# A change to a kernel

A Trainium2 kernel in Tile. Each change is traced through the code before it is run; then its result is given, and at the end why.

## The inputs

From the reference program:

~~~python
D_MODEL = 1024
BATCH = 1
SEQ = 256
DEPTH = 1
CHUNK = 64
N_META = 16
BLOCK = math.gcd(N_META, CHUNK)
N_MIXERS = 2
N_LAYERS_A = (DEPTH + N_MIXERS - 1) // N_MIXERS
N_LAYERS_B = DEPTH // N_MIXERS
EPS = 1e-6
D_FF = 2816
A_HEADS = 8
A_DK = D_MODEL // 2 // A_HEADS
A_DV = D_MODEL // A_HEADS
A_CONV = 4
A_QK = A_HEADS * A_DK
A_V = A_HEADS * A_DV
A_COLS = 2 * A_QK + 2 * A_V + 2 * A_HEADS
B_HEADS = 8
B_DK = 128
B_DV = D_MODEL // B_HEADS
B_F = B_HEADS * B_DK
B_I = B_HEADS * B_DV
B_COLS = 2 * B_F + 2 * B_I
DEPTH_2 = 2
N_A_LAYERS = DEPTH_2 // 2
N_B_LAYERS = DEPTH_2 - N_A_LAYERS
NEG_INF = -1e30
GDN_QK_HEADS = 8
GDN_V_HEADS = 16
GDN_HEAD_DIM = 128
GDN_QK_DIM = GDN_QK_HEADS * GDN_HEAD_DIM
GDN_V_DIM = GDN_V_HEADS * GDN_HEAD_DIM
GDN_CONV_DIM = 2 * GDN_QK_DIM + GDN_V_DIM
GDN_IN_DIM = GDN_CONV_DIM + GDN_V_DIM + 2 * GDN_V_HEADS
GDN_CONV_WIDTH = 4
GDN_CHUNK = 64
SWA_Q_HEADS = 16
SWA_KV_HEADS = 4
SWA_GROUP = SWA_Q_HEADS // SWA_KV_HEADS
SWA_WINDOW = 128
def setup_inputs(seed=0):
    out = dict(first_inputs(seed))
    for name, value in second_inputs(seed + 1).items():
        if name != "x":
            out[name + "_2"] = value
    return out
def setup_inputs(seed=0):
    import zlib
    import numpy as np
    out = dict(_drawn_inputs(seed))
    spreads = {}
    factors = {'a_conv_b': 3.451,
     'a_norm_w_2': 4.205,
     'a_out_norm_w_2': 6.774,
     'kv_norm_w_2': 8.0,
     'b_norm_w_2': 8.0,
     'b_sinks_2': 197.091,
     'ffn_norm_w_2': 4.184,
     'ffn_conv_b_2': 4.063,
     'final_norm_w_2': 22.533,
     'rel_bias_table_2': 3.201}
    for name, (base, spread) in spreads.items():
        noise = np.random.default_rng([zlib.crc32(name.encode()), seed]).standard_normal(out[name].shape)
        drawn = base * np.exp(spread * noise) if base else spread * noise
        out[name] = jnp.asarray(drawn.astype(out[name].dtype))
    for name, factor in factors.items():
        out[name] = (out[name] * factor).astype(out[name].dtype)
    return out
~~~

## The kernel

This version passes the check below. Parts that the changes do not touch are left out, as marked.

~~~python
import math
from contextlib import ExitStack, contextmanager
import numpy as np
import concourse.bass as bass
import concourse.tile as tile
from concourse import mybir
from concourse._compat import with_exitstack
F32 = mybir.dt.float32
F32R = mybir.dt.float32r
I32 = mybir.dt.int32
AF = mybir.ActivationFunctionType
ALU = mybir.AluOpType
AX = mybir.AxisListType
PSUM = bass.MemoryType.PSUM
DRAM = bass.MemoryType.DRAM
D = 1024
KD = 8
NM = 16
SEQ = 256
TT = NM + SEQ
KF = 22
EPS = 1e-6
NEG = -1e30
G_COL = 0
AC_W = 96
AC_B = AC_W + 32
GC_W = AC_B + 8
FC_W = GC_W + 128
FC_B = FC_W + 2 * 132
WO_C = FC_B + 88
NCOL = WO_C + 1
LOOK = 3
K_ID = 0
K_TRI = 128
K_ML = 256
K_GD = 512
K_LV = 640
NKC = K_LV + 64
class Weave:
    def __init__(self, pe):
        self.pe, self.now = pe, 0.0
        self.done, self.fillers, self.chains, self.active, self.delayed = set(), [], [], [], []
    def mark(self, *name):
        self.done.add(name)
    def later(self, gen, lat):
        self.delayed.append([self.now + lat, gen])
    def step(self):
        while self.fillers:
            try:
                r = next(self.fillers[0])
            except StopIteration:
                self.fillers.pop(0)
                return True
            if r is None:
                self.now += self.pe
                return True
            return False
        return False
    def advance(self, c, pool):
        try:
            cost, lat = next(c[1])
            self.now += cost
            c[0] = self.now + lat
        except StopIteration:
            pool.remove(c)
    def need(self, name):
        while name not in self.done:
            ready = [c for c in self.delayed if c[0] <= self.now]
            if ready:
                self.advance(ready[0], self.delayed)
            elif not self.step():
                self.now = min(c[0] for c in self.delayed)
    def run(self, conc):
        while self.chains or self.active or self.delayed or self.fillers:
            for c in list(self.chains):
                if len(self.active) < conc and all(d in self.done for d in c[0]):
                    self.active.append([self.now, c[1]])
                    self.chains.remove(c)
            pick = None
            for pool in (self.delayed, self.active):
                for c in pool:
                    if pick is None and c[0] <= self.now:
                        pick = (c, pool)
            if pick is not None:
                self.advance(*pick)
            elif not self.step():
                wait = [c[0] for c in self.delayed + self.active]
                self.now = min(wait) if wait else self.now
@with_exitstack
def stack_kernel(ctx, tc, w, xt, cols, rows, gw, baw, rel, kc, kb, out, dbg=None, stop=None):
    nc = tc.nc
    V, S, P_, T_ = nc.vector, nc.scalar, nc.gpsimd, nc.tensor
    const = ctx.enter_context(tc.tile_pool(name="const", bufs=1))
    wraw = ctx.enter_context(tc.tile_pool(name="wraw", bufs=4))
    wspl = ctx.enter_context(tc.tile_pool(name="wspl", bufs=5))
    act_p = ctx.enter_context(tc.tile_pool(name="act", bufs=1))
    wk = ctx.enter_context(tc.tile_pool(name="wk", bufs=2))
    sm = ctx.enter_context(tc.tile_pool(name="sm", bufs=2))
    pp = ctx.enter_context(tc.tile_pool(name="pp", bufs=1, space=PSUM))
    rot = [0]
    def ps_mm(tag=None):
        if tag is None:
            rot[0] += 1
            tag = "st" if rot[0] % 3 == 0 else "mm"
        return pp.tile([128, 512], F32, name=tag, tag=tag, bufs=2 if tag == "st" else 4)
    def ps_ax():
        return pp.tile([128, 512], F32, name="ax", tag="ax", bufs=2)
    state = {"next": 0, "half": {}, "extra": None, "end": 0}
    NH = 2 * w.shape[0]
    def in_extra(u):
        return state["extra"] is not None and u < state["end"] and u % 8 in (1, 4, 7)
    def load_half(u, raw=None):
        if raw is None:
            raw = wraw.tile([128, 1024], F32, name="raw", tag="raw")
            nc.sync.dma_start(out=raw, in_=w[u // 2, :, (u % 2) * 1024:(u % 2) * 1024 + 1024])
        pool = state["extra"] if in_extra(u) else wspl
        hi = pool.tile([128, 1024], F32R, name="whi", tag="whi")
        lo = pool.tile([128, 1024], F32R, name="wlo", tag="wlo")
# ... lines 119 to 125 left out
    def more_weights(first, tiles):
        with tc.tile_pool(name="wx", bufs=3) as pool:
            state["extra"], state["end"] = pool, (first + tiles) // 8
            yield
            state["extra"] = None
    def ahead(cur, want):
        while state["next"] < NH and state["next"] <= want:
            u = state["next"]
            extra = in_extra(u)
            live = [v for v in range(cur, u) if state["half"][v][2] is (state["extra"] if extra else wspl)]
            if u > cur and len(live) >= (3 if extra else 5):
                break
            load_half(u)
            state["next"] += 1
    def wtile(base, i):
        t = base + i
        hf = t // 8
        ahead(hf, hf + LOOK)
        hi, lo, _ = state["half"][hf]
        c = (t % 8) * 128
        return hi[:, c:c + 128], lo[:, c:c + 128]
    h = act_p.tile([128, KD, TT], F32, name="h")
    xh = act_p.tile([128, KD, TT], F32R, name="xh")
    xl = act_p.tile([128, KD, TT], F32R, name="xl")
    colt = const.tile([128, NCOL], F32, name="colt")
    kct = const.tile([128, NKC], F32, name="kct")
    rowt = const.tile([128, 64], F32, name="rowt")
    nc.sync.dma_start(out=h[:, 0:2, :], in_=xt[:, 0:2, :])
    nc.scalar.dma_start(out=colt[:, 0:96], in_=cols[:, 0:96])
    raw0 = wraw.tile([128, 1024], F32, name="raw", tag="raw")
# ... lines 156 to 164 left out
    ones = const.tile([128, 128], F32, name="ones")
    V.memset(ones, 1.0)
    epsc = const.tile([128, 2], F32, name="epsc")
    V.memset(epsc[:, 0:1], EPS)
    V.memset(epsc[:, 1:2], 4.0 * EPS)
    dm0 = const.tile([128, 1], F32, name="dm0")
    S.activation(out=dm0, in_=epsc[:, 0:1], func=AF.Silu)
    def after(first, then):
        tc.add_manual_dep(then.ins, first.ins.name,
                          mybir.DependencyInfo(mybir.DependencyClass.NoSync, mybir.DependencyReason.DATA),
                          reason="order")
    lastsilu = [None]
    background = []
    def gcol(i, k):
        return colt[:, G_COL + i * 8 + k:G_COL + i * 8 + k + 1]
    def mm3(ps, wt, x, first, last):
        hi, lo = wt
        xhh, xll = x
        T_.matmul(ps, hi, xhh, start=first, stop=False)
        T_.matmul(ps, hi, xll, start=False, stop=False)
        T_.matmul(ps, lo, xhh, start=False, stop=last)
    def proj_m(base, m, kt, rhs, T, tag=None):
        ps = ps_mm(tag)[:, :T]
        for k in range(kt):
            mm3(ps, wtile(base, m * kt + k), rhs(k), k == 0, k == kt - 1)
        return ps
    def proj(base, nm, kt, rhs, T, evac, group=0, mid=None):
        m = 0
        if group:
            pss = [ps_mm()[:, :T] for _ in range(group)]
            for k in range(kt):
                xhh, xll = rhs(k)
                wts = [wtile(base, k * group + j) for j in range(group)]
                for j in range(group):
                    T_.matmul(pss[j], wts[j][0], xhh, start=(k == 0), stop=False)
                for j in range(group):
                    T_.matmul(pss[j], wts[j][1], xhh, start=False, stop=False)
                for j in range(group):
                    T_.matmul(pss[j], wts[j][0], xll, start=False, stop=(k == kt - 1))
            if mid is not None:
                mid()
            for j in range(group):
                evac(j, pss[j])
            m = group
        for m in range(m, nm):
            evac(m, proj_m(base, m, kt, rhs, T))
    def rsqrt_dve(v, n, pool):
        y = pool.tile([128, n], F32, name="rq_y")
        t = pool.tile([128, n], F32, name="rq_t")
# ... lines 214 to 223 left out
    class Norm:
        def __init__(self, T, pe=False):
            self.T = T
            self.pe = [ps_ax(), ps_ax()] if pe else None
            self.acc = wk.tile([128, TT], F32, name="acc", tag="acc", bufs=2)
            self.n = 0
        def add(self, src, warm=True):
            a = self.acc[:, :self.T]
            if self.pe is not None:
                sq = wk.tile([128, TT], F32, name="sq", tag="sq", bufs=3)
                S.activation(out=sq[:, :self.T], in_=src, func=AF.Square)
                for i in range(2):
                    T_.matmul(self.pe[i][:, 0:1], sq[:, i * 128:i * 128 + 128], ones[:, 0:1],
                              start=self.n == 0, stop=self.n == KD - 1)
                a = sq
            elif self.n == 0:
                S.activation(out=a, in_=src, func=AF.Square)
            else:
                sq = wk.tile([128, TT], F32, name="sq", tag="sq", bufs=3)
                S.activation(out=sq[:, :self.T], in_=src, func=AF.Square)
                if self.n < KD - 1:
                    V.tensor_tensor(out=a, in0=a, in1=sq[:, :self.T], op=ALU.add)
                else:
                    self.last = sq
            self.n += 1
            if self.n == 4 and warm:
                d = sm.tile([128, 1], F32, name="dmy", tag="dmy")
                S.activation(out=d, in_=a[:, 0:1], func=AF.Sqrt)
        def finish(self, half=False, act=True):
            T = self.T
# ... lines 254 to 256 left out
            sd = sm.tile([128, 3], F32, name="sd", tag="sd")
            if self.pe is not None:
                for i in range(n):
                    V.tensor_scalar(out=sd[:, i:i + 1], in0=self.pe[i][:, 0:1], scalar1=c / D, scalar2=c * EPS,
# ... lines 261 to 272 left out
            if act:
                S.activation(out=sd[:, :n], in_=sd[:, :n], func=AF.Sqrt)
                rt = sm.tile([128, 3], F32, name="rt", tag="rt", bufs=3)
# ... lines 276 to 283 left out
            rb = wk.tile([128, TT], F32, name="rb", tag="rb", bufs=2)
            S.copy(rb[:, :T], pb[:, :T])
            self.pb = pb
            return rt, rb
    def prep(k, gi, t0):
        hk = h[:, k, t0:]
        S.activation(out=xh[:, k, t0:], in_=hk, func=AF.Identity, scale=gcol(gi, k))
        V.scalar_tensor_tensor(out=xl[:, k, t0:], in0=hk, scalar=gcol(gi, k),
                               in1=xh[:, k, t0:].bitcast(F32), op0=ALU.mult, op1=ALU.subtract)
    def prep_full(k, gi, t0, rb):
        hk = h[:, k, t0:]
        T = TT - t0
        xn = wk.tile([128, TT], F32, name="xn", tag="sq", bufs=3)
        V.scalar_tensor_tensor(out=xn[:, :T], in0=hk, scalar=gcol(gi, k), in1=rb[:, :T],
                               op0=ALU.mult, op1=ALU.mult)
        S.copy(xh[:, k, t0:], xn[:, :T])
        V.tensor_tensor(out=xl[:, k, t0:], in0=xn[:, :T], in1=xh[:, k, t0:].bitcast(F32), op=ALU.subtract)
    def rescale(gi, t0, rb):
        for k in range(KD):
            prep_full(k, gi, t0, rb)
    def xrhs(t0):
        return lambda k: (xh[:, k, t0:], xl[:, k, t0:])
    def split(dh, dl, src):
        S.copy(dh, src)
        V.tensor_tensor(out=dl, in0=src, in1=dh.bitcast(F32), op=ALU.subtract)
    def done(name):
        if dbg is not None and name in dbg:
            nc.sync.dma_start(out=dbg[name], in_=h)
        return stop == name
    def down(base, kt, rhs, T, t0, post, fin, group=0):
        if post is None:
            def evac(m, ps):
                V.tensor_tensor(out=h[:, m, t0:], in0=ps, in1=h[:, m, t0:], op=ALU.add)
                fin(m)
            proj(base, KD, kt, rhs, T, evac, group)
            return
        gi, half = post
        nrm = Norm(T)
        with tc.tile_pool(name="yg", bufs=1) as yp:
            yg = yp.tile([128, KD, TT], F32, name="yg")
            def evac(m, ps):
                nrm.add(ps)
                S.activation(out=yg[:, m, :T], in_=ps, func=AF.Identity, scale=gcol(gi, m))
            proj(base, KD, kt, rhs, T, evac, group)
            _, rb = nrm.finish(half)
            for m in range(KD):
                t = wk.tile([128, TT], F32, name="t1", tag="t1", bufs=2)
# ... lines 331 to 333 left out
    def ffn(base, T, t0, rb, conv, post, fin, group=4, gi=None):
        with tc.tile_pool(name="hid", bufs=1) as hp, more_weights(base, 66 * KD):
            hh = hp.tile([128, KF, T], F32R, name="hh")
            hl = hp.tile([128, KF, T], F32R, name="hl")
            pend = {}
            def evac(m, ps):
# ... lines 340 to 342 left out
                t = wk.tile([128, TT], F32, name="fu", tag=f"fu{m % 2}", bufs=3 - m % 2)[:, :T]
                if conv is None:
                    V.tensor_tensor(out=t, in0=ps, in1=rb[:, :T], op=ALU.mult)
                else:
                    c = j + KF * (m % 2)
                    wc = lambda tap: colt[:, FC_W + conv * 132 + tap * 44 + c:FC_W + conv * 132 + tap * 44 + c + 1]
                    if m < group:
                        zr = wk.tile([128, TT], F32, name="zr", tag="sq", bufs=3)[:, :T]
# ... lines 351 to 360 left out
                else:
                    s = pend.pop(j)
                    V.tensor_tensor(out=t, in0=s, in1=t, op=ALU.mult)
                    split(hh[:, j, :], hl[:, j, :], t)
            proj(base, 2 * KF, KD, xrhs(t0), T, evac, group=group, mid=None if gi is None else lambda: rescale(gi, t0, rb))
            down(base + 2 * KF * KD, KF, lambda k: (hh[:, k, :], hl[:, k, :]), T, t0, post, fin, 2)
    base = 0
# ... lines 368 to 382 left out
    def fin(m):
        prep(m, 2, 0)
        if m == KD - 1:
            for k in range(KD):
                n1.add(h[:, k, :])
    ffn(base, TT, 0, rb, None, (1, True), fin, group=0)
    base += 66 * KD
    _, rb = n1.finish()
    if done("ffn1"):
        return
    def lnsig(x, n, pool, dep=None):
        a = pool.tile([128, n], F32, name="lg_a")
        V.scalar_tensor_tensor(out=a, in0=x, scalar=-1.0, in1=x, op0=ALU.mult, op1=ALU.max)
        e = pool.tile([128, n], F32, name="lg_e")
        ins = S.activation(out=e, in_=a, func=AF.Exp, scale=-1.0)
        if dep is not None:
            after(dep, ins)
        V.tensor_scalar(out=a, in0=e, scalar1=2.0, scalar2=None, op0=ALU.add)
        V.reciprocal(a, a)
        y = pool.tile([128, n], F32, name="lg_y")
# ... lines 403 to 410 left out
    def fin(m):
        prep(m, 4, NM)
        if m == KD - 1:
            for k in range(KD):
                n2.add(h[:, k, NM:])
    with tc.tile_pool(name="ml", bufs=1) as mp, tc.tile_pool(name="mw", bufs=2) as mq, more_weights(base, 32 * KD):
        qk = mp.tile([128, 8, TT], F32, name="qk")
        va = mp.tile([128, 3, 8, 130], F32, name="va")
        hh = mp.tile([128, 8, SEQ], F32R, name="mhh")
        hl = mp.tile([128, 8, SEQ], F32R, name="mhl")
        P_.memset(va[:, :, :, 128:130], 1.0)
        gwt = mp.tile([128, KD, 16], F32, name="gwt")
        nc.gpsimd.dma_start(out=gwt, in_=gw)
        gwh = mp.tile([128, KD, 16], F32R, name="gwh")
        gwl = mp.tile([128, KD, 16], F32R, name="gwl")
        split(gwh, gwl, gwt)
        def ev_qk(m, ps):
            c = (4, 5, 6, 7, 0, 1, 2, 3)[m]
            zr = wk.tile([128, TT], F32, name="zr", tag="fu0", bufs=3)
            V.tensor_tensor(out=zr, in0=ps, in1=rb, op=ALU.mult)
            wc = lambda tap: colt[:, AC_W + tap * 8 + c:AC_W + tap * 8 + c + 1]
            y = wk.tile([128, TT], F32, name="cy", tag="fu1", bufs=2)
            S.activation(out=y, in_=zr, func=AF.Identity, scale=wc(3), bias=colt[:, AC_B + c:AC_B + c + 1])
            for d in (1, 2, 3):
                V.scalar_tensor_tensor(out=y[:, d:], in0=zr[:, :TT - d], scalar=wc(3 - d), in1=y[:, d:],
                                       op0=ALU.mult, op1=ALU.add)
            lastsilu[0] = S.activation(out=qk[:, c, :], in_=y, func=AF.Silu)
        def ev_v(m, ps):
            vr = wk.tile([128, TT], F32, name="vr", tag="fu0", bufs=3)
            V.tensor_tensor(out=vr, in0=ps, in1=rb, op=ALU.mult)
            pt = ps_ax()
            T_.transpose(pt[:, 0:128], vr[:, NM:NM + 128], ident)
            T_.transpose(pt[:, 128:256], vr[:, NM + 128:], ident)
            T_.transpose(pt[:16, 256:384], vr[:, 0:NM], ident)
            S.copy(va[:, 1:3, m, 0:128], pt[:, 0:256].rearrange("p (a b) -> p a b", a=2))
            S.copy(va[:16, 0, m, 0:128], pt[:16, 256:384])
        proj(base, 4, KD, xrhs(0), TT, ev_v, group=4)
        def vp(m):
            ev_v(m, proj_m(base, vpos[m], KD, xrhs(0), TT))
        def kqp(m):
            ev_qk(m, proj_m(base, kqpos[m], KD, xrhs(0), TT))
# ... lines 452 to 454 left out
        g_sb = mp.tile([128, 3, 16], F32, name="g_sb")
# ... lines 456 to 458 left out
        gr = mp.tile([16, TT], F32, name="gr")
        V.tensor_tensor(out=gr, in0=psg[:16, :TT], in1=rb[:16, :], op=ALU.mult)
        kqp(0)
        vp(4)
        pgt = ps_ax()
        for i, (o, n) in enumerate(((0, 128), (NM, 128), (NM + 128, 128))):
# ... lines 465 to 467 left out
        fx = mp.tile([128, 24], F32, name="fx")
        V.tensor_copy(fx.rearrange("p (a b) -> p a b", a=3), g_sb[:, :, 8:16])
        lg = lnsig(fx, 24, mp)
        lf = mp.tile([128, 3, 8], F32, name="lf")
# ... lines 472 to 474 left out
        kqp(1)
        vp(5)
        psf = ps_ax()
        T_.matmul(psf[:16, 0:8], tri[:16, :16], lf[:16, 0, :], start=True, stop=True)
# ... lines 479 to 483 left out
        F_ = mp.tile([128, 2, 8], F32, name="F_")
        V.tensor_copy(F_, psf[:, 8:24].rearrange("p (a b) -> p a b", a=2))
        G_ = mp.tile([128, 3, 8], F32, name="G_")
# ... lines 487 to 490 left out
        kqp(2)
        vp(6)
        pst = ps_ax()
        T_.transpose(pst[:8, 0:16], G_[:16, 0, :], ident[:16, :16])
        T_.transpose(pst[:8, 16:144], G_[:, 1, :], ident)
        T_.transpose(pst[:8, 144:272], G_[:, 2, :], ident)
        gt = mp.tile([8, TT], F32, name="gt")
        V.tensor_copy(gt, pst[:8, :TT])
        mt = mp.tile([8, TT], F32, name="mt")
        V.tensor_tensor_scan(out=mt, data0=gt, data1=gt, initial=0.0, op0=ALU.max, op1=ALU.max)
        kqp(3)
        vp(7)
        psm = ps_ax()
        for i in range(2):
            T_.transpose(psm[:, i * 8:i * 8 + 8], mt[:, NM + i * 128:NM + i * 128 + 128], ident[:8, :8])
        M_ = mp.tile([128, 2, 8], F32, name="M_")
        V.tensor_copy(M_, psm[:, 0:16].rearrange("p (a b) -> p a b", a=2))
        wms, wxs, pns, ogs = {}, {}, {}, {}
        def exp_after(ins):
            after(lastsilu[0], ins)
        def sc(hd):
# ... lines 512 to 519 left out
            wx = mq.tile([128, 384], F32, name="wx", tag="wx", bufs=3)
# ... lines 521 to 525 left out
            wm = mq.tile([16, 256], F32, name="wm", tag="wm", bufs=3)
# ... lines 527 to 533 left out
        def num(hd):
# ... lines 535 to 542 left out
            dn = sm.tile([128, 2], F32, name="dn", tag="dn")
# ... lines 544 to 547 left out
            hb = mq.tile([128, 2, 128], F32, name="hb", tag="hb")
# ... lines 549 to 551 left out
        def fin_head(hd):
            hb = pns.pop(hd)
            pt = ps_ax()
            for i in range(2):
                T_.transpose(pt[:, i * 128:i * 128 + 128], hb[:, i, :], ident)
            y = mq.tile([128, 256], F32, name="my", tag="my")
            V.scalar_tensor_tensor(out=y, in0=ogs.pop(hd), scalar=1.0, in1=pt[:, 0:256], op0=ALU.add, op1=ALU.mult)
            split(hh[:, hd, :], hl[:, hd, :], y)
        def ogp(m):
            ps = proj_m(base, ogpos[m], KD, xrhs(NM), SEQ)
            t = wk.tile([128, TT], F32, name="ot", tag="fu0", bufs=3)
            V.tensor_tensor(out=t[:, :SEQ], in0=ps, in1=rb[:, NM:], op=ALU.mult)
            og = mq.tile([128, SEQ], F32, name="og", tag="og", bufs=6)
            S.activation(out=og, in_=t[:, :SEQ], func=AF.Tanh, scale=0.5)
            ogs[m] = og
# ... lines 567 to 569 left out
        em = mp.tile([128, 2, 8], F32, name="em")
# ... lines 571 to 586 left out
        base += 8 * KD
    if done("ml"):
        return
    _, rb = n2.finish()
    gdr = ctx.enter_context(tc.tile_pool(name="gdr", bufs=1, space=DRAM))
    ud = [gdr.tile([128, 16, 128], F32, name=f"ud{i}") for i in range(2)]
    xyd = [gdr.tile([128, 16, 256], F32, name=f"xyd{i}") for i in range(2)]
    def zero(i, j):
        nc.gpsimd.dma_start(out=xyd[i][:, 2 * j:2 * j + 2, :].rearrange("p a (b c) -> p (a b) c", c=128),
                            in_=ml_mask[:, 128:256].unsqueeze(1).to_broadcast([128, 4, 128]))
    background[:] = [lambda i=i, j=j: zero(i, j) for i in range(2) for j in range(8)]
    n3 = []
    def fin(m):
        prep(m, 6, NM)
        if m == 0:
            n3.append(Norm(SEQ, True))
        n3[0].add(h[:, m, NM:])
    ffn(base, SEQ, NM, rb, None, (5, True), fin)
    base += 66 * KD
    if done("ffn2"):
        return
    _, rb = n3[0].finish()
    n4 = Norm(SEQ)
    with tc.tile_pool(name="gd", bufs=1) as gp, tc.tile_pool(name="gw", bufs=2) as gq:
        def unit():
            return gp.tile([128, SEQ], F32, name="u1k", tag="u1k", bufs=54)
        def unit_r():
            return gp.tile([128, SEQ], F32R, name="u1k", tag="u1k", bufs=54)
        Vn = gp.tile([128, 2, 16, 128], F32, name="Vn")
        bat = unit()
        nc.gpsimd.dma_start(out=bat, in_=baw.rearrange("p a b -> p (a b)"))
        bah, bal = unit_r(), unit_r()
        split(bah, bal, bat)
        bah = bah.rearrange("p (a b) -> p a b", a=KD)
        bal = bal.rearrange("p (a b) -> p a b", a=KD)
        r16 = [gp.tile([128, 4, 128], F32, name=f"R16_{i}") for i in range(3)]
        for r in r16:
            P_.memset(r, 0.0)
        pss = ps_mm("mm")
        qT, kT = {}, {}
        def conv4(c, ps, scaled=True):
            if not scaled:
                zr = wk.tile([128, TT], F32, name="zr", tag="sq", bufs=3)[:, :SEQ]
                V.tensor_tensor(out=zr, in0=ps, in1=rb[:, :SEQ], op=ALU.mult)
                ps = zr
            wc = lambda tap: colt[:, GC_W + tap * 32 + c:GC_W + tap * 32 + c + 1]
            y = wk.tile([128, TT], F32, name="gy", tag="fu0", bufs=3)[:, :SEQ]
            S.activation(out=y, in_=ps, func=AF.Copy, scale=wc(3))
            for d in (1, 2, 3):
                V.scalar_tensor_tensor(out=y[:, d:], in0=ps[:, :SEQ - d], scalar=wc(3 - d), in1=y[:, d:],
                                       op0=ALU.mult, op1=ALU.add)
            return y
        fill = Weave(pe=0.32)
        def ev_qk(m, ps):
            y = conv4((m + 8) % 16, ps, m >= 4)
            dst = unit()
            (kT if m < 8 else qT)[m % 8] = dst
            lastsilu[0] = S.activation(out=dst, in_=y, func=AF.Silu)
            fill.later(sumsq(m, dst), 4.0 + (6.0 + 2.0 * m if m < 4 else 2.0))
        def sumsq(m, src):
            sq = wk.tile([128, TT], F32, name="sq", tag="sq", bufs=3)
            S.activation(out=sq[:, :SEQ], in_=src, func=AF.Square)
            yield 0.0, 2.0
            for i in range(2):
                T_.matmul(pss[:, i * 16 + m:i * 16 + m + 1], sq[:, i * 128:i * 128 + 128], ones[:, 0:1],
                          start=True, stop=True)
            fill.mark("q", m)
            yield 0.43, 0.0
        def qkp(m):
            ps = ps_mm()[:, :SEQ]
            for k in range(KD):
                mm3(ps, wtile(base, m * KD + k), xrhs(NM)(k), k == 0, k == KD - 1)
                yield
            ev_qk(m, ps)
        def vp(m):
            ps = ps_mm(None if m < 8 else "st")[:, :SEQ]
            b0 = base + (128 + m * KD if m < 8 else 192 + (2 + m) * KD)
            for k in range(KD):
                mm3(ps, wtile(b0, k), xrhs(NM)(k), k == 0, k == KD - 1)
                yield
            y = conv4(16 + m, ps)
            if m < 8:
                lastsilu[0] = S.activation(out=y, in_=y, func=AF.Silu)
            else:
                t = wk.tile([128, TT], F32, name="vs", tag="fu1", bufs=2)[:, :SEQ]
                S.activation(out=t, in_=y, func=AF.Tanh, scale=0.5)
                V.scalar_tensor_tensor(out=y, in0=t, scalar=1.0, in1=y, op0=ALU.add, op1=ALU.mult)
            if m == 7:
                fill.mark("v7")
            fill.later(vt(m, y), 4.5)
        def vt(m, y):
            while ("n",) not in fill.done:
                yield 0.0, 0.5
            pt = ps_ax()
            for i in range(2):
                T_.transpose(pt[:, i * 128:i * 128 + 128], y[:, i * 128:i * 128 + 128], ident)
            for i in range(2):
                S.activation(out=Vn[:, i, m, :], in_=pt[:, i * 128:i * 128 + 128], func=AF.Copy,
                             scale=(nk if m < 8 else nkh)[:, i, m // 2:m // 2 + 1])
            fill.mark("v", m)
            yield 0.43, 0.0
        bar = gp.tile([32, SEQ], F32, name="bar")
        bab = gp.tile([128, 2, 32], F32, name="bab")
        def gates():
            psb = ps_ax()
            for k in range(KD):
                mm3(psb[:32, :SEQ], (bah[:, k, :], bal[:, k, :]), xrhs(NM)(k), k == 0, k == KD - 1)
            S.copy(bar, psb[:32, :SEQ])
            yield 2.6, 2.0
            pbt = ps_ax()
            for i in range(2):
                T_.transpose(pbt[:, i * 32:i * 32 + 32], bar[:, i * 128:i * 128 + 128], ident[:32, :32])
            V.tensor_copy(bab, pbt[:, 0:64].rearrange("p (a b) -> p a b", a=2))
            yield 0.2, 0.0
            fill.mark("b")
        ssk = gp.tile([128, 2, 8], F32, name="ssk")
        nq2 = gp.tile([128, 2, 8], F32, name="nq2")
        nk = gp.tile([128, 2, 8], F32, name="nk")
        nkh = gp.tile([128, 2, 8], F32, name="nkh")
        rk2 = gp.tile([128, 2, 8], F32, name="rk2")
        ax_ = gp.tile([128, 2, 16], F32, name="ax_")
        ea = gp.tile([128, 16], F32, name="ea")
        gg = gp.tile([128, 2, 16], F32, name="gg")
        bt = gp.tile([128, 2, 16], F32, name="bt")
        cc = gp.tile([128, 2, 16], F32, name="cc")
        cn = gp.tile([128, 2, 16], F32, name="cn")
        gc = gp.tile([128, 2, 16], F32, name="gc")
        gx = gp.tile([128, 16], F32, name="gx")
        def ex(*args, **kw):
            after(lastsilu[0], S.activation(*args, **kw))
        def norms():
            psv = pss[:, 0:32].rearrange("p (a b) -> p a b", a=2)
            V.tensor_scalar(out=ssk, in0=psv[:, :, 0:8], scalar1=EPS, scalar2=None, op0=ALU.add)
            V.tensor_scalar(out=nq2, in0=psv[:, :, 8:16], scalar1=EPS, scalar2=4.0 * 128.0 * EPS,
                            op0=ALU.add, op1=ALU.mult)
            sskf = ssk.rearrange("p a b -> p (a b)")
            rk = rsqrt_dve(sskf, 16, gp)
            V.tensor_tensor(out=nk.rearrange("p a b -> p (a b)"), in0=sskf, in1=rk, op=ALU.mult)
            V.tensor_scalar(out=nkh, in0=nk, scalar1=0.5, scalar2=None, op0=ALU.mult)
            V.reciprocal(rk2.rearrange("p a b -> p (a b)"), sskf)
            fill.mark("n")
            yield 0.0, 0.0
        def gates2():
            V.tensor_tensor(out=ax_, in0=bab[:, :, 16:32],
                            in1=rowt[:, 16:32].unsqueeze(1).to_broadcast([128, 2, 16]), op=ALU.add)
            axf = ax_.rearrange("p a b -> p (a b)")
            lg = lnsig(axf, 32, gp, lastsilu[0])
            V.tensor_scalar(out=axf, in0=axf, scalar1=0.0, scalar2=None, op0=ALU.max)
            V.scalar_tensor_tensor(out=axf, in0=lg, scalar=2.0, in1=axf, op0=ALU.mult, op1=ALU.add)
            ex(out=ea, in_=rowt[:, 32:48], func=AF.Exp)
            V.scalar_tensor_tensor(out=gg, in0=ax_, scalar=-1.0, in1=ea.unsqueeze(1).to_broadcast([128, 2, 16]),
                                   op0=ALU.mult, op1=ALU.mult)
            ex(out=bt, in_=bab[:, :, 0:16], func=AF.Exp, scale=-1.0)
            btf = bt.rearrange("p a b -> p (a b)")
            V.tensor_scalar(out=btf, in0=btf, scalar1=1.0, scalar2=None, op0=ALU.add)
            V.reciprocal(btf, btf)
            for i in range(2):
                V.tensor_tensor(out=cc[:, i, :].rearrange("p (a b) -> p a b", b=2),
                                in0=bt[:, i, :].rearrange("p (a b) -> p a b", b=2),
                                in1=rk2[:, i, :].unsqueeze(2).to_broadcast([128, 8, 2]), op=ALU.mult)
            V.tensor_scalar(out=cn, in0=cc, scalar1=-1.0, scalar2=None, op0=ALU.mult)
            yield 0.0, 7.0
            pgc = ps_ax()
            for i in range(2):
                T_.matmul(pgc[:, i * 16:i * 16 + 16], tri, gg[:, i, :], start=True, stop=True)
            T_.matmul(pgc[:, 32:48], ones, gg[:, 0, :], start=True, stop=True)
            V.tensor_copy(gc, pgc[:, 0:32].rearrange("p (a b) -> p a b", a=2))
            V.tensor_tensor(out=gx, in0=pgc[:, 32:48], in1=gc[:, 0, :], op=ALU.subtract)
            yield 0.3, 2.5
            fill.mark("g")
        N21, A, zs, hhs, hls = {}, {}, {}, {}, {}
        def diag(t, n):
            return [bass.AP(tensor=t.tensor, offset=t.offset + (256 * 8 * n + n) * a,
                            ap=[[8 * n, 16], [128 * n, 16], [1, n]]) for a in range(8)]
        def zp(m):
            ps = ps_mm("st")[:, :SEQ]
            b0 = base + 192 + (m if m < 10 else m + 8) * KD
            for k in range(KD):
                mm3(ps, wtile(b0, k), xrhs(NM)(k), k == 0, k == KD - 1)
                yield
            t = wk.tile([128, TT], F32, name="zt", tag="fu1", bufs=2)[:, :SEQ]
            S.activation(out=t, in_=ps, func=AF.Tanh, scale=0.5)
            z = unit()
            V.scalar_tensor_tensor(out=z, in0=t, scalar=1.0, in1=ps, op0=ALU.add, op1=ALU.mult)
            zs[m] = z
            fill.mark("z", m)
        def stage1(q8):
            kt, qt = kT.pop(q8), qT.pop(q8)
# ... lines 775 to 781 left out
            for j in range(2):
# ... lines 783 to 787 left out
                dc = gq.tile([128, 384], F32, name="dc", tag="dc", bufs=2)
# ... lines 789 to 806 left out
        def front(hf):
            for q8 in range(4 * hf, 4 * hf + 4):
                yield from stage1(q8)
            fill.mark("s", hf)
        def invert(hf):
            B = gp.tile([128, 16, 16], F32, name="B", tag="B", bufs=1)
            for a, src in enumerate(diag(ud[hf], 16)):
                (nc.gpsimd if a % 2 else nc.sync).dma_start(out=B[16 * a:16 * a + 16], in_=src)
            Z = gp.tile([128, 16, 16, 2], F32, name="Zs", tag="Zs", bufs=1)
            X, Y = Z[:, :, :, 0], Z[:, :, :, 1]
            P_.memset(Z, 0.0)
            P_.memset(Z.rearrange("p a b t -> p (a b t)")[:, 0:512:34], 1.0)
            yield 0.0, 9.0
            for i in range(1, 16):
                t = gp.tile([128, 15, 15], F32, name="tmp", tag="tmp", bufs=1)
                V.tensor_tensor(out=t[:, 0:i, 0:i], in0=X[:, 0:i, 0:i].rearrange("p k j -> p j k"),
                                in1=B[:, 0:i, i].unsqueeze(1).to_broadcast([128, i, i]), op=ALU.mult)
                V.reduce_sum(out=X[:, i, 0:i], in_=t[:, 0:i, 0:i], axis=AX.X)
                yield 0.0, 0.6
            S.copy(Y, X.rearrange("p i j -> p j i"))
            for a, dst in enumerate(diag(xyd[hf], 32)):
                (nc.gpsimd if a % 2 else nc.sync).dma_start(out=dst, in_=Z[16 * a:16 * a + 16].rearrange("p a b t -> p a (b t)"))
            yield 0.0, 6.0
            fill.mark("i", hf)
        def levels(q8):
            u = [unit(), unit()]
            for j in range(2):
                c0 = 4 * (q8 % 4) + 2 * j
                nc.sync.dma_start(out=u[j], in_=ud[q8 // 4][:, c0:c0 + 2, :])
            XY = gq.tile([128, 4, 256], F32, name="XY", tag="XY", bufs=3)
            g0 = 4 * (q8 % 4)
            nc.sync.dma_start(out=XY, in_=xyd[q8 // 4][:, g0:g0 + 4, :])
            xyv = XY.rearrange("p g (c t) -> p g c t", t=2)
            xyh = XY.rearrange("p g (b h n t) -> p g b h n t", h=2, n=16, t=2)
            X, Y = xyv[:, :, :, 0], xyv[:, :, :, 1]
            yield 0.0, 3.0
            R = r16[q8 % 3]
            def us(g, r0, nr, c0, ncl):
                return u[g // 2][r0:r0 + nr, (g % 2) * 128 + c0:(g % 2) * 128 + c0 + ncl]
            Rh = R.rearrange("p g (b h n) -> p g b h n", h=2, n=16)
            def pv(t):
                return t.rearrange("p (g b n) -> p g b n", g=4, n=16)
            pr = ps_mm("mm")
            for g in range(4):
                T_.matmul(pr[:, g * 64:g * 64 + 64], us(g, 0, 128, 0, 128), xyh[:, g, :, 0, :, 0], start=True, stop=True)
# ... lines 852 to 855 left out
            px = ps_mm("mm")
            for g in range(4):
                T_.matmul(px[:, g * 64:g * 64 + 64], R[:, g, :], xyh[:, g, :, 1, :, 1], start=True, stop=True)
            for g in range(4):
                T_.matmul(px[:, 256 + g * 64:256 + g * 64 + 64], Y[:, g], Rh[:, g, :, 0, :], start=True, stop=True)
            for h_, t_, c in ((0, 0, 256), (1, 1, 0)):
                V.tensor_tensor(out=xyh[:, :, :, h_, :, t_], in0=xyh[:, :, :, h_, :, t_], in1=pv(px[:, c:c + 256]),
                                op=ALU.add)
            yield 1.7, 1.3
            r32 = gq.tile([128, 4, 32], F32, name="r32", tag="r32", bufs=3)
            pr = ps_mm("mm")
            for b in (0, 64):
                for g in range(4):
                    T_.matmul(pr[b + 32:b + 64, g * 32:g * 32 + 32], us(g, b, 32, b + 32, 32), X[b:b + 32, g, b:b + 32],
                              start=True, stop=True)
            for b in (32, 96):
                S.copy(r32[b:b + 32], pr[b:b + 32, 0:128].rearrange("p (g n) -> p g n", g=4))
# ... lines 873 to 886 left out
            r64 = gq.tile([128, 4, 64], F32, name="r64", tag="r64", bufs=3)
# ... lines 888 to 898 left out
        def solve(q8, Y):
            n21 = N21.pop(q8)
            pcs = [unit(), unit()]
            pc = [pcs[g // 2][:, (g % 2) * 128:(g % 2) * 128 + 128] for g in range(4)]
            fill.need(("v", 2 * q8))
            fill.need(("v", 2 * q8 + 1))
            pw = ps_mm("mm")
            for j in range(2):
# ... lines 907 to 926 left out
        def outp(q8, pc):
            aa = A.pop(q8)
            po = ps_mm("mm")
            ss = sm.tile([128, 4], F32, name="ss", tag="ss")
# ... lines 931 to 941 left out
            rv = sm.tile([128, 4], F32, name="rv", tag="rv")
# ... lines 943 to 953 left out
            for j in range(2):
                vh = 2 * q8 + j
                fill.need(("z", vh))
                y = gq.tile([128, 256], F32, name="gyo", tag="gyo", bufs=1)
                V.scalar_tensor_tensor(out=y, in0=pt[:, j * 256:j * 256 + 256], scalar=colt[:, WO_C:WO_C + 1],
                                       in1=zs.pop(vh), op0=ALU.mult, op1=ALU.mult)
                hhs[vh], hls[vh] = unit_r(), unit_r()
                split(hhs[vh], hls[vh], y)
            yield 0.85, 1.5
            fill.mark("h", q8)
        base_o = base + 48 * KD
        def op_first():
            pss = [ps_mm("st")[:, :SEQ], ps_mm("st")[:, :SEQ], ps_ax()[:, :SEQ], ps_ax()[:, :SEQ]]
            for k in range(16):
                while ("h", k // 2) not in fill.done:
                    yield ("h", k // 2)
                for j in range(4):
                    mm3(pss[j], wtile(base_o, 4 * k + j), (hhs[k], hls[k]), k == 0, k == 15)
                    yield
            for j in range(4):
                ev_o(j, pss[j])
        def ev_o(m, ps):
            V.tensor_tensor(out=h[:, m, NM:], in0=ps, in1=h[:, m, NM:], op=ALU.add)
            prep(m, 9, NM)
            n4.add(h[:, m, NM:])
        proj(base, 4, KD, xrhs(NM), SEQ, ev_qk, group=4, mid=lambda: rescale(6, NM, rb))
        fill.fillers = [qkp(m) for m in range(4, 16)] + [vp(m) for m in range(8)] + [zp(m) for m in range(10)]
        fill.fillers += [vp(m) for m in range(8, 16)] + [zp(m) for m in range(10, 16)] + [op_first()]
        fill.chains = [([("q", 4)], gates()), ([("q", m) for m in range(16)], norms()), ([("v7",), ("b",)], gates2()),
                       ([("g",)], front(0)), ([("s", 0)], invert(0)), ([("s", 0)], front(1)),
                       ([("s", 1), ("i", 0)], invert(1))]
        fill.chains += [([("i", q8 // 4)] + ([("h", q8 - 3)] if q8 > 2 else []), levels(q8)) for q8 in range(8)]
        fill.run(5)
        for m in range(4, KD):
            ev_o(m, proj_m(base_o, m, 16, lambda k: (hhs[k], hls[k]), SEQ))
        base += 64 * KD
    if done("gdn"):
        return
    _, rb = n4.finish()
    n5 = Norm(SEQ)
    def fin(m):
        prep(m, 7, NM)
        n5.add(h[:, m, NM:])
    bctx = ctx.enter_context(ExitStack())
    bp = bctx.enter_context(tc.tile_pool(name="bias", bufs=1))
    relt = bp.tile([32, 16], F32, name="relt")
    kbt = bp.tile([33, 384], F32, name="kbt")
    msk = bp.tile([16, 384], F32, name="msk")
    bv = bp.tile([16, 384], F32, name="bv")
    Tb = bp.tile([128, 16, 256], F32, name="Tb")
    bvd = gdr.tile([16, 16, 384], F32, name="bvd")
    def bias_in():
        nc.gpsimd.dma_start(out=relt, in_=rel)
        nc.gpsimd.dma_start(out=kbt, in_=kb)
        nc.gpsimd.dma_start(out=msk, in_=bass.AP(tensor=kb.tensor, offset=kb.offset + 32 * 384, ap=[[0, 16], [1, 384]]))
    def bias_rows():
        pb = ps_ax()
        T_.matmul(pb[:16, 0:384], relt, kbt[:32, :], start=True, stop=True)
        V.tensor_tensor(out=bv, in0=pb[:16, 0:384], in1=msk, op=ALU.add)
        nc.gpsimd.dma_start(out=bvd.rearrange("q h x -> h q x"), in_=bv.unsqueeze(1).to_broadcast([16, 16, 384]))
    def bias_tile(a):
        nc.gpsimd.dma_start(out=Tb[16 * a:16 * a + 16], in_=bass.AP(
            tensor=bvd.tensor, offset=bvd.offset + 127 - 16 * a, ap=[[16 * 384 - 1, 16], [384, 16], [1, 256]]))
    background[:] = [bias_in, lambda: None, bias_rows, lambda: None] + [lambda a=a: bias_tile(a) for a in range(8)]
    ffn(base, SEQ, NM, rb, 0, None, fin, gi=9)
    base += 66 * KD
    if done("ffn3"):
        return
    rt, rb = n5.finish()
    n6 = Norm(SEQ)
    def fin(m):
        prep(m, 10, NM)
        n6.add(h[:, m, NM:])
    with more_weights(base, 20 * KD), tc.tile_pool(name="at", bufs=1) as ap_, tc.tile_pool(name="aw", bufs=2) as aq:
        kk = ap_.tile([128, 2, SEQ], F32, name="kk")
        vt = ap_.tile([128, 2, 256], F32, name="vt")
        hh = ap_.tile([128, 8, SEQ], F32R, name="ahh")
        hl = ap_.tile([128, 8, SEQ], F32R, name="ahl")
        def ev_kv(m, ps):
            if m < 2:
                V.tensor_tensor(out=kk[:, m, :], in0=ps, in1=rb[:, :SEQ], op=ALU.mult)
            else:
                t = wk.tile([128, TT], F32, name="vtt", tag="fu0", bufs=3)[:, :SEQ]
                S.copy(t, ps)
                pt = ps_ax()
                for i in range(2):
                    T_.transpose(pt[:, i * 128:i * 128 + 128], t[:, i * 128:i * 128 + 128], ident)
                for i in range(2):
                    S.activation(out=vt[:, i, (m - 2) * 128:(m - 2) * 128 + 128], in_=pt[:, i * 128:i * 128 + 128],
                                 func=AF.Copy, scale=rt[:, i:i + 1])
        proj(base, 4, KD, xrhs(NM), SEQ, ev_kv, group=4)
# ... lines 1045 to 1048 left out
        def qp(m):
            ps = proj_m(base, m, KD, xrhs(NM), SEQ)
            qt = aq.tile([128, SEQ], F32, name="qt", tag="qt", bufs=2)
            V.tensor_tensor(out=qt, in0=ps, in1=rb[:, :SEQ], op=ALU.mult)
            qts[m] = qt
        def hq_of(m, hf):
            return (m if m < 4 else m + 4) + 4 * hf
        def sco(m):
            qt = qts.pop(m)
            h0 = hq_of(m, 0)
            mx = sm.tile([128, 2, 2], F32, name="mx", tag="mx")
            ss = []
            for hf in range(2):
# ... lines 1062 to 1068 left out
                s = aq.tile([128, 384], F32, name="s", tag="s", bufs=4)
# ... lines 1070 to 1076 left out
            nm = sm.tile([128, 2, 2], F32, name="nm", tag="nm")
            dn = sm.tile([128, 2, 2], F32, name="adn", tag="adn", bufs=3)
            es = sm.tile([128, 2, 2], F32, name="es", tag="es")
# ... lines 1080 to 1093 left out
        def pv(m):
            ss, dn = pts.pop(m)
            pTs = []
            for hf in range(2):
                pt = ps_ax()
                for i in range(3):
                    T_.transpose(pt[:, i * 128:i * 128 + 128], ss[hf][:, i * 128:i * 128 + 128], ident)
                pT = aq.tile([128, 384], F32, name="pT", tag="pT", bufs=3)
                S.copy(pT, pt[:, 0:384])
                pTs.append(pT)
            po = ps_mm()
            for hf in range(2):
                kv = hq_of(m, hf) // 4
                v0 = vt[:, 0, kv * 64:kv * 64 + 64]
                v1 = vt[:, 1, kv * 64:kv * 64 + 64]
                pT = pTs[hf]
                o0 = hf * 64
                T_.matmul(po[:, o0:o0 + 64], pT[:, 0:128], v0, start=True, stop=True)
                T_.matmul(po[:, 128 + o0:128 + o0 + 64], pT[:, 128:256], v0, start=True, stop=False)
                T_.matmul(po[:, 128 + o0:128 + o0 + 64], pT[:, 256:384], v1, start=False, stop=True)
            on = aq.tile([128, 256], F32, name="on", tag="on", bufs=2)
            V.tensor_tensor(out=on.rearrange("p (n f d) -> p n f d", n=2, f=2),
                            in0=po[:, 0:256].rearrange("p (n f d) -> p n f d", n=2, f=2),
                            in1=dn.rearrange("p f n -> p n f").unsqueeze(3).to_broadcast([128, 2, 2, 64]),
                            op=ALU.mult)
            px = ps_ax()
            for i in range(2):
                T_.transpose(px[:, i * 128:i * 128 + 128], on[:, i * 128:i * 128 + 128], ident)
            S.copy(hh[:, m, :], px[:, 0:256])
            V.tensor_tensor(out=hl[:, m, :], in0=px[:, 0:256], in1=hh[:, m, :].bitcast(F32), op=ALU.subtract)
# ... lines 1124 to 1135 left out
    bctx.close()
    if done("attn"):
        return
    _, rb = n6.finish()
    n7 = Norm(SEQ)
    ffn(base, SEQ, NM, rb, 1, None, lambda m: n7.add(h[:, m, NM:]), gi=10)
    base += 66 * KD
    if done("ffn4"):
        return
    _, rb = n7.finish()
    for k in range(KD):
        o = wk.tile([128, TT], F32, name="o", tag="sq", bufs=3)[:, :SEQ]
        V.scalar_tensor_tensor(out=o, in0=h[:, k, NM:], scalar=gcol(11, k), in1=rb[:, :SEQ],
                               op0=ALU.mult, op1=ALU.mult)
        nc.sync.dma_start(out=out[:, k, :], in_=o)
def _tiles(wm, order, group=0):
    k, m = wm.shape
    t = wm.reshape(k // 128, 128, m // 128, 128).transpose(2, 0, 1, 3)[order]
    return np.concatenate([t[:group].transpose(1, 0, 2, 3).reshape(-1, 128, 128), t[group:].reshape(-1, 128, 128)])
def _buckets():
    n = np.arange(128)
    nf = np.maximum(n, 1).astype(np.float32)
    large = 16 + (np.log(nf / np.float32(16)) / np.float32(math.log(8.0)) * np.float32(16)).astype(np.int32)
    return np.where(n < 16, n, np.minimum(large, 31))
def layout(inputs):
# ... lines 1161 to 1164 left out
    d8 = list(range(8))
    parts = []
    wi, wo_, ai = f("ffn_w_in")[0], f("ffn_w_out")[0], f("a_w_in")[0]
    up, dn = f("ffn_w_up_2"), f("ffn_w_down_2")
    gi = f("a_w_in_2")[0]
    parts += [_tiles(wi[0], ff), _tiles(wo_[0], d8, 2)]
    parts += [_tiles(ai[:, :3072], [8, 9, 10, 11, 4, 12, 5, 13, 6, 14, 7, 15, 0, 16, 1, 17, 2, 18, 3, 19, 20, 21, 22, 23], 4),
              _tiles(f("a_w_out")[0], d8, 4)]
    parts += [_tiles(wi[1], ff, 4), _tiles(wo_[1], d8, 2)]
    parts += [_tiles(gi[:, :6144], [*range(8, 16), *range(8), *range(16, 24), *range(32, 42), *range(24, 32), *range(42, 48)], 4),
              _tiles(f("a_w_out_2")[0], d8, 4)]
    parts += [_tiles(up[0], ff, 4), _tiles(dn[0], d8, 2)]
    hp = [hh for j in range(4) for hh in (j, 4 + j)] + [hh for j in range(4) for hh in (8 + j, 12 + j)]
    wq = f("b_w_q_2")[0].reshape(D, 16, 64)[:, hp].reshape(D, D)
    wo2 = f("b_w_o_2")[0].reshape(16, 64, D)[hp].reshape(D, D)
    parts += [_tiles(f("w_kv_2"), [0, 1, 2, 3], 4), _tiles(wq, d8), _tiles(wo2, d8, 4)]
    parts += [_tiles(up[1], ff, 4), _tiles(dn[1], d8, 2)]
    total = sum(p.shape[0] for p in parts)
    w = np.empty((total // 16, 128, 16, 128), np.float32)
    i = 0
    for p in parts:
        n = p.shape[0] // 16
        w[i:i + n] = p.reshape(n, 16, 128, 128).transpose(0, 2, 1, 3)
# ... lines 1188 to 1198 left out
    gw = ai[:, 3072:].reshape(8, 128, 16).transpose(1, 0, 2)
    baw = gi[:, 6144:].reshape(8, 128, 32).transpose(1, 0, 2)
    s = np.arange(128)[:, None]
    t = np.arange(128)[None]
# ... lines 1203 to 1217 left out
def kernel(**inputs):
# ... lines 1219 to 1223 left out
    for n, a in arrs.items():
        arrays[f"in_{n}"] = a
        args[n] = nc.dram_tensor(f"in_{n}", a.shape, mybir.dt.from_np(a.dtype), kind="ExternalInput").ap()
    out = nc.dram_tensor("out_t", (128, 8, SEQ), F32, kind="ExternalOutput").ap()
# ... lines 1228 to 1234 left out
~~~

## The check

Each version is built for the chip and then run in the instruction-level simulator with its race detector on. The run must end, and the outputs must be finite and agree with the reference within bounds. A version can fail by a data race, a semaphore race, a deadlock, NaN or inf, wrong values, a read of memory that it has not written, or a refusal by the build. The simulator fills memory that was never written with NaN and refuses most reads of bytes that still belong to an earlier tile. Tile gives a tile its slot at its first write; tiles of one tag take their slots in the order in which the code first writes them, while other ready work may be reordered; a deadlock over slots is found when the kernel is built.

## Change 1, to the kernel above

~~~diff
--- before.py
+++ after.py
@@ -609,9 +609,9 @@
     n4 = Norm(SEQ)
     with tc.tile_pool(name="gd", bufs=1) as gp, tc.tile_pool(name="gw", bufs=2) as gq:
         def unit():
-            return gp.tile([128, SEQ], F32, name="u1k", tag="u1k", bufs=54)
+            return gp.tile([128, SEQ], F32, name="u1k", tag="u1k", bufs=56)
         def unit_r():
-            return gp.tile([128, SEQ], F32R, name="u1k", tag="u1k", bufs=54)
+            return gp.tile([128, SEQ], F32R, name="u1k", tag="u1k", bufs=56)
         Vn = gp.tile([128, 2, 16, 128], F32, name="Vn")
         bat = unit()
         nc.gpsimd.dma_start(out=bat, in_=baw.rearrange("p a b -> p (a b)"))
@@ -619,7 +619,7 @@
         split(bah, bal, bat)
         bah = bah.rearrange("p (a b) -> p a b", a=KD)
         bal = bal.rearrange("p (a b) -> p a b", a=KD)
-        r16 = [gp.tile([128, 4, 128], F32, name=f"R16_{i}") for i in range(3)]
+        r16 = [gp.tile([128, 4, 128], F32, name=f"R16_{i}") for i in range(2)]
         for r in r16:
             P_.memset(r, 0.0)
         pss = ps_mm("mm")
@@ -660,7 +660,7 @@
             ev_qk(m, ps)
         def vp(m):
             ps = ps_mm(None if m < 8 else "st")[:, :SEQ]
-            b0 = base + (128 + m * KD if m < 8 else 192 + (2 + m) * KD)
+            b0 = base + (128 + m * KD if m < 8 else 192 + (8 + m) * KD)
             for k in range(KD):
                 mm3(ps, wtile(b0, k), xrhs(NM)(k), k == 0, k == KD - 1)
                 yield
@@ -760,7 +760,7 @@
                             ap=[[8 * n, 16], [128 * n, 16], [1, n]]) for a in range(8)]
         def zp(m):
             ps = ps_mm("st")[:, :SEQ]
-            b0 = base + 192 + (m if m < 10 else m + 8) * KD
+            b0 = base + 192 + m * KD
             for k in range(KD):
                 mm3(ps, wtile(b0, k), xrhs(NM)(k), k == 0, k == KD - 1)
                 yield
@@ -840,7 +840,7 @@
             xyh = XY.rearrange("p g (b h n t) -> p g b h n t", h=2, n=16, t=2)
             X, Y = xyv[:, :, :, 0], xyv[:, :, :, 1]
             yield 0.0, 3.0
-            R = r16[q8 % 3]
+            R = r16[q8 % 2]
             def us(g, r0, nr, c0, ncl):
                 return u[g // 2][r0:r0 + nr, (g % 2) * 128 + c0:(g % 2) * 128 + c0 + ncl]
             Rh = R.rearrange("p g (b h n) -> p g b h n", h=2, n=16)
@@ -861,6 +861,7 @@
             for h_, t_, c in ((0, 0, 256), (1, 1, 0)):
                 V.tensor_tensor(out=xyh[:, :, :, h_, :, t_], in0=xyh[:, :, :, h_, :, t_], in1=pv(px[:, c:c + 256]),
                                 op=ALU.add)
+            fill.mark("r", q8)
             yield 1.7, 1.3
             r32 = gq.tile([128, 4, 32], F32, name="r32", tag="r32", bufs=3)
             pr = ps_mm("mm")
@@ -977,12 +978,12 @@
             prep(m, 9, NM)
             n4.add(h[:, m, NM:])
         proj(base, 4, KD, xrhs(NM), SEQ, ev_qk, group=4, mid=lambda: rescale(6, NM, rb))
-        fill.fillers = [qkp(m) for m in range(4, 16)] + [vp(m) for m in range(8)] + [zp(m) for m in range(10)]
-        fill.fillers += [vp(m) for m in range(8, 16)] + [zp(m) for m in range(10, 16)] + [op_first()]
+        fill.fillers = [qkp(m) for m in range(4, 16)] + [vp(m) for m in range(8)] + [zp(m) for m in range(16)]
+        fill.fillers += [vp(m) for m in range(8, 16)] + [op_first()]
         fill.chains = [([("q", 4)], gates()), ([("q", m) for m in range(16)], norms()), ([("v7",), ("b",)], gates2()),
                        ([("g",)], front(0)), ([("s", 0)], invert(0)), ([("s", 0)], front(1)),
                        ([("s", 1), ("i", 0)], invert(1))]
-        fill.chains += [([("i", q8 // 4)] + ([("h", q8 - 3)] if q8 > 2 else []), levels(q8)) for q8 in range(8)]
+        fill.chains += [([("i", q8 // 4)] + [("h", q8 - 3)] * (q8 > 2) + [("r", q8 - 2)] * (q8 > 1), levels(q8)) for q8 in range(8)]
         fill.run(5)
         for m in range(4, KD):
             ev_o(m, proj_m(base_o, m, 16, lambda k: (hhs[k], hls[k]), SEQ))
@@ -1171,7 +1172,7 @@
     parts += [_tiles(ai[:, :3072], [8, 9, 10, 11, 4, 12, 5, 13, 6, 14, 7, 15, 0, 16, 1, 17, 2, 18, 3, 19, 20, 21, 22, 23], 4),
               _tiles(f("a_w_out")[0], d8, 4)]
     parts += [_tiles(wi[1], ff, 4), _tiles(wo_[1], d8, 2)]
-    parts += [_tiles(gi[:, :6144], [*range(8, 16), *range(8), *range(16, 24), *range(32, 42), *range(24, 32), *range(42, 48)], 4),
+    parts += [_tiles(gi[:, :6144], [*range(8, 16), *range(8), *range(16, 24), *range(32, 48), *range(24, 32)], 4),
               _tiles(f("a_w_out_2")[0], d8, 4)]
     parts += [_tiles(up[0], ff, 4), _tiles(dn[0], d8, 2)]
     hp = [hh for j in range(4) for hh in (j, 4 + j)] + [hh for j in range(4) for hh in (8 + j, 12 + j)]
~~~

### Trace

1. The hunks, in order.
 - `unit()` and `unit_r()`: tag `u1k` goes from 54 to 56 buffers of `[128, SEQ]`.
 - `r16`: three tiles `R16_0..2` become two, each `[128, 4, 128]` F32, zeroed by GpSimd.
 - `vp`: for m >= 8 the weight offset becomes `192 + (8 + m) * KD`.
 - `zp`: the weight offset becomes `192 + m * KD` for every m.
 - `levels`: `R = r16[q8 % 2]`.
 - `levels`: a new mark `("r", q8)` after the two `xyh` adds. It is Python scheduling state, not a semaphore.
 - `fill.fillers`: all 16 `zp` come before `vp(8..15)`.
 - `fill.chains`: a level with q8 > 1 also waits for `("r", q8 - 2)`.
 - `layout`: column blocks 32..47 come before 24..31.

2. Space. A unit is 256 x 4 = 1024 bytes per partition, so two more add 2048. One `R16` tile is 4 x 128 x 4 = 2048 bytes, and one is removed. Both are in pool `gp`, so its total is unchanged. No space fault arises.

3. Do the weight offsets agree with the packed order? The `_tiles` order list gives positions: 0..15 are q/k blocks, 16..23 are blocks 16..23 (v0..v7), 24..39 are blocks 32..47 (z0..z15), and 40..47 are blocks 24..31 (v8..v15). Each position is eight tiles.
 - `zp(0)`: 192 = 24 x 8. `zp(9)`: 264 = 33 x 8, block 41. `zp(15)`: 312 = 39 x 8, block 47.
 - `vp(7)`: 128 + 56 = 184 = 23 x 8. `vp(8)`: 192 + 128 = 320 = 40 x 8, block 24. `vp(15)`: 192 + 184 = 376 = 47 x 8, block 31.
 The last tile is 383, and `base_o = base + 48 * KD` begins at 384. The list still has 48 distinct blocks, so the array size is unchanged. The group of four at the head is untouched.

4. Does the weight stream still run forward? `wtile` loads half u in rising order through `state["next"]`, and a half becomes dead once `cur` passes it. Fillers now visit tiles 192..319 for z, then 320..383 for v8..v15, then `op_first` from 384. Each filler finishes before the next, because `step` always uses `self.fillers[0]`. The tile index never steps back, so no half is read after `cur` has passed it.

5. Is `R` overwritten before it is read? Its writes lie in the omitted lines 852 to 855; its printed reads are the `px` matmuls through `R[:, g, :]` and `Rh`. With two tiles, levels 0 and 2 share `R16_0`, 1 and 3 share `R16_1`, and 5 and 7 share `R16_1`. Emission order matters: Tile orders accesses as emitted, so a level-2 write emitted before level 0's `px` would change values. Level 2 cannot be activated until `("r", 0)` is in `done`, and that mark is reached only after level 0's `px` matmuls and both adds are emitted. Level 7 waits for `("r", 5)` in the same way. Tile then makes the real write wait for the earlier matmuls' reads.

6. Could `R` be read after the mark? The next printed stage uses `r32`, `us` and `X`, then `r64`; part of this is left out, and the printed lines show no later read of `R`. The zero area outside the columns that the levels write comes from `for r in r16: P_.memset(r, 0.0)`, which covers both remaining tiles, and each index `q8 % 2` is in range.

7. Can the new dependency stall `Weave.run`? Levels 0 and 1 need only `("i", 0)`. Level 2 needs `("r", 0)`, level 3 `("r", 1)` and `("h", 0)`, and level 7 `("r", 5)` and `("h", 4)`. Every dependency points to a lower q8, so there is no cycle. With `conc` 5 and `invert(1)` active, levels 0 and 1 can still run. The list product with a Boolean is `[]` or one element, and `all(...)` sees tuples of the right form.

8. Do `fill.need` calls still end? `solve(4)` needs `("v", 8)`. If absent, `need` advances ready delayed entries or calls `step`, which completes remaining z fillers, then `vp(8)`, which queues `vt(8, y)`; after 4.5 of model time that marks `("v", 8)`. `op_first`, which can block on `("h", ...)`, stands after every v and z. `outp` needs `("z", vh)`; `zp(10)` to `zp(15)` now come sooner than before. No filler waits on a level ahead of these.

9. Are the other rotating tags safe? `zp` takes one `st` bank and a `fu1` tile; the `st` bank is released by the last read in the same filler. `vp(8..15)` run consecutively: eight steps at 0.32 are 2.56 each, while a `y` in `fu0` waits about 4.5 for `vt`. Thus about two of the three `fu0` tiles are pending while the next is written. `op_first` still takes two `st` and two `ax`, after all users of `st` among the fillers.

10. Does holding z longer exhaust `u1k`? Up to six more z units (10..15) are live before the v8..v15 fillers, against two new buffers. The units in `stage1` and parts of `solve` are left out, so an exact peak cannot be formed. The printed part: 16 z; two u per level; two `pcs` per `solve`; four `hhs`/`hls` per q8, minus two z each time `outp` completes. `kT` and `qT` are popped by `stage1`. At most three levels overlap through `("h", q8 - 3)`, and the new `("r", q8 - 2)` delays the third until it is past `px`, which trims overlap.

11. Would the late end be worse? After the last level 32 `hhs`/`hls` units remain and every z is popped; that is below 56. The suspect point is the first levels, with 16 z held and most of `A` and `N21` live. The printed lines do not show more than 56 there, and no cycle is established.

12. Data values: z uses the same `ps` to `Tanh` to multiply path, and v8..15 use the same `nkh` scaling, whose producer `norms` marks `("n",)` before any `vt` proceeds. No new operand crosses engines or memories.

13. Weighing. The weight permutation, offsets and filler order agree at each traced place; the ring of `R`, cut from three tiles to two, is closed by `("r", q8 - 2)`; the bytes balance exactly. The riskiest new access is the write of `R` by level q8 into the tile level q8 - 2 read, closed by `fill.mark("r", q8)` standing after `px`. The remaining possible fault is slot exhaustion in `u1k`, found at build as a deadlock, but nothing printed reaches it. The forecast is a pass.

Verdict before the run: it passes the check (chance of passing: 77 in 100).

### Result

The version deadlocked.

~~~text
DeadlockException: Deadlock detected!
Tile ax_10350 (needed by I-10351, InstMatmult from kernel.py::682) is waiting for a slot of tag 'ax' (without tag= or offset=, a tile's tag is its name) of pool 'pp' (bufs=2); all of that tag's slots are held by ax_10276, ax_10277.
Tile st_10739 (needed by I-10747, InstMatmult from kernel.py::183) is waiting for a slot of tag 'st' (without tag= or offset=, a tile's tag is its name) of pool 'pp' (bufs=2); all of that tag's slots are held by st_10274, st_10275.
Tile whi_10742 (needed by I-10744, InstTensorCopy from kernel.py::120) is waiting for a slot of tag 'whi' (without tag= or offset=, a tile's tag is its name) of pool 'wspl' (bufs=5); all of that tag's slots are held by whi_10545, whi_10576, whi_10624, whi_10655, whi_10686.
Tile raw_10878 (needed by I-10879, InstDMACopy from kernel.py::115) is waiting for a slot of tag 'raw' (without tag= or offset=, a tile's tag is its name) of pool 'wraw' (bufs=4); all of that tag's slots are held by raw_10740, raw_10771, raw_10809, raw_10840.
Tile gyo_10484 (needed by I-10485, InstTensorScalarPtr from kernel.py::959) is waiting for a slot of tag 'gyo' (without tag= or offset=, a tile's tag is its name) of pool 'gw' (bufs=1); all of that tag's slots are held by gyo_10478.
If the tiles on a line above must be live at the same time, raise bufs= for their tag or give some of them another tag.
  line 1229, in kernel: with tile.TileContext(nc) as tc:
~~~

## Trying a fix

The message says ax_10350, wanted by the transpose at kernel.py::682 in `vt`, waits while ax_10276 and ax_10277 fill both `ax` slots. Those two, with st_10274 and st_10275, are the four accumulators that `op_first` creates together. They live until k = 15, which needs `("h", 7)`, hence `solve(7)` and every v. A `vt` is queued 4.5 after its `vp`; the change removed `zp(10..15)` from between `vp(15)` and `op_first`, so a late `vt` is emitted behind the accumulators. The st, whi, raw and gyo lines likely follow from this block. A repair can emit all sixteen `vt` before `op_first` touches `ax`. Waiting inside `op_first` does so and keeps the new filler order; a third `ax` bank would not fit PSUM's eight.

~~~diff
--- before.py
+++ after.py
@@ -965,4 +965,6 @@
         base_o = base + 48 * KD
         def op_first():
+            while any(("v", m) not in fill.done for m in range(16)):
+                yield "v"
             pss = [ps_mm("st")[:, :SEQ], ps_mm("st")[:, :SEQ], ps_ax()[:, :SEQ], ps_ax()[:, :SEQ]]
             for k in range(16):
~~~

Each `("v", m)` is marked only after its transposes and both `Vn` copies are emitted, so every `vt` takes `ax` before the accumulators do. The yielded value is not None: `step` returns False and `run` or `need` moves time to a queued `vt`, so the wait ends. No tile is added. Left is the risk of another `ax` user in a left-out line, or a `u1k` shortage at 56 that this fault hid; the later start of `op_first` makes the former less likely. Chance of passing: 85 in 100.

The patched version passed the check.

The pass confirms that holding `op_first` back removes this build deadlock with 56 `u1k` buffers; it was not run on a chip. The patch cures the fault and gives up only the overlap of the first heads with the last `vt`. "A `vt` is queued 4.5 after its `vp`" is inexact: it is queued when its `vp` ends and becomes ready 4.5 later. "moves time to a queued `vt`" holds for `need`; `run` takes the earliest delayed or active entry.

## Why change 1 failed

The rule is in the section on the check: a tile takes its slot at its first write, in code order per tag, so an accumulation that holds all banks of a tag must not come before a transpose of that tag that its own inputs need. Before the change only model time protected this: `zp(10)` to `zp(15)` add 6 × 8 × 0.32 = 15.36, more than the 4.5 of `vt`. No `done` mark did.

On a chip. The build stops while the instructions are being ordered, so no program exists and nothing reaches a chip.

The trace in hindsight. Step 9 went wrong. It said "`op_first` still takes two `st` and two `ax`, after all users of `st` among the fillers", and checked `st` only. It did not ask who else still had to take `ax`. The same step had the numbers: `vp` lasts 2.56 and `vt` waits 4.5, so when `vp(15)` ends, `vt(15)` has 4.5 left and `vt(14)` about 1.94, apart from costs added by other chains.

Step 8 assumed that `op_first` "stands after every v and z". It stands after every `vp`; `("v", m)` is marked later, by the delayed `vt`. Its walk through `need` followed Python marks, which do end, and left out the slots.

Reading `pt = ps_ax()` in `vt` against `ps_ax` with `bufs=2`, and the six `zp` that the change moved away, would have shown it.

The possible `u1k` exhaustion of steps 10 and 13 is not in the message; the patched version has the same 56 buffers and passed. Step 13 was false where it called that exhaustion the remaining possible fault.

To carry over. When fillers are reordered ahead of an accumulation that holds all slots of a tag until late inputs arrive, check that every delayed generator those inputs need has already taken its slot of that tag, not merely been queued.
